# A change to a kernel

A Trainium2 kernel in raw Bass. Each change is traced through the code before it is run; then its result is given, and at the end why.

## The inputs

From the reference program:

~~~python
D_MODEL = 1024
BATCH = 1
SEQ = 1024
DEPTH = 2
DEC_BATCH = 8
DEC_SEQ = 8
PAST_LEN = 512
PAGE_SIZE = 128
N_EVEN = (DEPTH + 1) // 2
N_ODD = DEPTH // 2
N_HEADS = 8
HEAD_DIM = 64
N_KV_HEADS = 2
KV_GROUP = N_HEADS // N_KV_HEADS
D_ATTN = N_HEADS * HEAD_DIM
D_KV = N_KV_HEADS * HEAD_DIM
N_IDX_HEADS = 8
D_IDX = 64
TOPK_MAX = 256
Q_BLOCK = 128
ROPE_THETA = 10000.0
POOL_WINDOWS = (2, 4, 8, 16)
N_POOL_GROUPS = 4
D_POOL = D_MODEL // 2
D_POOL_GROUP = D_POOL // N_POOL_GROUPS
POOL_BUF = 15
D_IN_EVEN = D_ATTN + 2 * D_KV + N_IDX_HEADS * D_IDX + D_IDX + N_IDX_HEADS + D_POOL
D_OUT_EVEN = D_ATTN + D_POOL
D_SGU = D_MODEL
N_SGU_HEADS = 8
D_SGU_HEAD = D_SGU // N_SGU_HEADS
CHUNK = 128
D_FF = -(-8 * D_MODEL // (3 * 256)) * 256
EPS = 1e-6
kernel_name = 'hybrid_dsa_pool_gmlp_decode_step'
_drawn_inputs = setup_inputs
def setup_inputs(seed: int = 0) -> dict:
    key = jax.random.key(seed)
    ks = jax.random.split(key, 32)
    f32 = jnp.float32
    n_pages = PAST_LEN // PAGE_SIZE
    n_pool = (DEC_BATCH * n_pages * 5) // 4
    def nrm(k, shape, scale=1.0):
        return scale * jax.random.normal(k, shape, f32)
    def gain(k, shape):
        return 1.0 + 0.05 * jax.random.normal(k, shape, f32)
    page_table = jax.random.permutation(ks[6], n_pool)[:DEC_BATCH * n_pages].reshape(DEC_BATCH, n_pages).astype(jnp.int32)
    return {
        'x_prompt': nrm(ks[0], (BATCH, SEQ, D_MODEL)),
        'x_sample': nrm(ks[1], (DEC_BATCH, DEC_SEQ, D_MODEL)),
        'cache_k': nrm(ks[2], (N_EVEN, n_pool, PAGE_SIZE, N_KV_HEADS, HEAD_DIM)),
        'cache_v': nrm(ks[3], (N_EVEN, n_pool, PAGE_SIZE, N_KV_HEADS, HEAD_DIM)),
        'cache_idx_k': nrm(ks[4], (N_EVEN, n_pool, PAGE_SIZE, D_IDX)),
        'state_pool': nrm(ks[5], (N_EVEN, DEC_BATCH, POOL_BUF, D_POOL)),
        'page_table': page_table,
        'norm_mix_pre': gain(ks[7], (DEPTH, D_MODEL)),
        'norm_mix_post': gain(ks[8], (DEPTH, D_MODEL)),
        'norm_ffn_pre': gain(ks[9], (DEPTH, D_MODEL)),
        'norm_ffn_post': gain(ks[10], (DEPTH, D_MODEL)),
        'w_in_even': nrm(ks[11], (N_EVEN, D_MODEL, D_IN_EVEN), D_MODEL ** -0.5),
        'w_out_even': nrm(ks[12], (N_EVEN, D_OUT_EVEN, D_MODEL), D_OUT_EVEN ** -0.5),
        'w_pool_group': nrm(ks[13], (N_EVEN, N_POOL_GROUPS, D_POOL_GROUP, D_POOL_GROUP), D_POOL_GROUP ** -0.5),
        'pool_scale': gain(ks[14], (N_EVEN, D_POOL)),
        'w_in_odd': nrm(ks[15], (N_ODD, D_MODEL, 2 * D_SGU), D_MODEL ** -0.5),
        'sgu_norm_g': gain(ks[16], (N_ODD, D_SGU)),
        'sgu_norm_b': nrm(ks[17], (N_ODD, D_SGU), 0.02),
        'w_spatial': nrm(ks[18], (N_ODD, N_SGU_HEADS, CHUNK, CHUNK), CHUNK ** -0.5),
        'b_spatial': gain(ks[19], (N_ODD, N_SGU_HEADS, CHUNK)),
        'w_out_odd': nrm(ks[20], (N_ODD, D_SGU, D_MODEL), D_SGU ** -0.5),
        'w_ffn_gate_up': nrm(ks[21], (DEPTH, D_MODEL, 2 * D_FF), D_MODEL ** -0.5),
        'w_ffn_down': nrm(ks[22], (DEPTH, D_FF, D_MODEL), D_FF ** -0.5),
    }
def setup_inputs(seed=0):
    import zlib
    import numpy as np
    out = dict(_drawn_inputs(seed))
    spreads = {}
    factors = {'sgu_norm_b': 2.881}
    for name, (base, spread) in spreads.items():
        noise = np.random.default_rng([zlib.crc32(name.encode()), seed]).standard_normal(out[name].shape)
        drawn = base * np.exp(spread * noise) if base else spread * noise
        out[name] = __import__('jax').numpy.asarray(drawn.astype(out[name].dtype))
    for name, factor in factors.items():
        out[name] = (out[name] * factor).astype(out[name].dtype)
    return out
~~~

## The kernel

This version passes the check below. Parts that the changes do not touch are left out, as marked.

~~~python
from contextlib import ExitStack
import numpy as np
import concourse.bass as bass
from concourse import mybir
F32 = mybir.dt.float32
F32R = mybir.dt.float32r
BF16 = mybir.dt.bfloat16
I32 = mybir.dt.int32
ALU = mybir.AluOpType
ACT = mybir.ActivationFunctionType
AX = mybir.AxisListType
ds = bass.ds
P = 128
D = 1024
NB = D // P
SEQ = 1024
DB, DT = 8, 8
NS = DB * DT
PAST = 512
PAGE = 128
NPG = PAST // PAGE
HEADS, HD = 8, 64
FF = 2816
FH = FF // P // 2
# ... lines 25 to 33 left out
CHOSEN, INVALID, DUMMY, SPLITTER = -3.0e38, -1.0e38, -2.9e38, -2.0e38
MASK = 1.0e30
# ... lines 36 to 57 left out
    inv = np.zeros((P, 64))
# ... lines 59 to 70 left out
    half = HD // 2
# ... lines 72 to 78 left out
    def __init__(self, name, g, kt, iters, nd, free, layer=0, half=0):
        self.name, self.g, self.kt, self.iters, self.nd, self.free = name, g, kt, iters, nd, free
        self.layer, self.half = layer, half
# ... lines 82 to 86 left out
def phases():
    out = [Phase("in", 0, 8, 8, 2, "aa"), Phase("in", 1, 8, 8, 2, "aa")]
    def channel(g, layer):
        for h in range(2):
            out.append(Phase("gu", g, 8, FH, 2, "dd", layer, h))
            out.append(Phase("dn", g, FH, 4, 2, "aa" if h == 0 else "dd", layer, h))
# ... lines 93 to 104 left out
    for ph in out:
        ph.c0, ph.win = chunk, list(win)
        ph.base = {k: v for k, v in freed.items()}
        ph.prev = [(prev.free[p], freed[prev.free[p], p]) if prev else None for p in (0, 1)]
        ph.hb = FH * gus + 1
        gus += ph.name == "gu"
        ph.off = chunk % 2
# ... lines 112 to 116 left out
        ph.end = {k: v for k, v in freed.items()}
# ... lines 118 to 129 left out
def build_kernel(nc, ins, outs):
    ph_list = phases()
    by = {(q.name, q.g, q.layer, q.half): q for q in ph_list}
    def phase(name, g, layer=0, half=0):
        return by[name, g, layer, half]
    with ExitStack() as ctx:
        start = (nc.sbuf_base + 63) // 64 * 64
        cursor = [start]
        def place(name, shape, dt, at=None):
            size = 2 if dt == BF16 else 4
            n = size * int(np.prod(shape[1:]))
            if at is None:
                at = cursor[0]
                cursor[0] = (at + n + 31) // 32 * 32
                assert cursor[0] <= nc.sbuf_usable_end, (name, cursor[0], nc.sbuf_usable_end)
            return nc.alloc_sbuf_tensor_at(name, shape, dt, offset=at), at
        X, x_at = place("resid", [P, NB, T[1]], F32)
        AR, a_at = place("act_split", [P, 2, NB, T[1]], F32R)
        HR, h_at = place("hidden_split", [P, 2, FH, T[1]], F32R)
        Y, y_at = place("mixed", [P, NB, T[1]], F32)
        WR, _ = place("w_raw", [P, 2, FH * P], F32)
# ... lines 151 to 157 stand in the diff
        SA, sa_at = place("scores0", [P, 896], F32)
        SQ, sq_at = place("squares", [P, 2, T[1]], F32)
        TT, tt_at = place("temps", [P, 2, T[1]], F32)
        SS, _ = place("square_sums", [P, 5 * P], F32)
        RT, _ = place("root_rstd", [P, 2, 5], F32)
        CT, ct_at = place("constants", [P, NKEEP], F32)
        GC, _ = place("gains", [P, 84], F32)
        IDB, _ = place("ident_bf16", [P, P], BF16)
        MCB, _ = place("causal_bf16", [P, P], BF16)
        IWT, _ = place("idx_weights_t", [8, NS], F32)
        M8, _ = place("top8", [P, 5, 8], F32)
        NSUM, _ = place("square_totals", [P, 4], F32)
        MX, _ = place("row_stats", [P, 4, 16], F32)
        PGT, _ = place("pages", [1, DB * NPG], I32)
        T16, _ = place("first_windows", [P, 16], F32)
        ZERO, _ = place("zero_columns", [P, 16], F32)
        RB1, eb_at = place("root_of_input1", [P, T[1]], F32)
        EB, _ = place("spread_bf16", [NS, DB, NS], BF16, eb_at)
        def over(name, shape, dt, base, words):
            return place(name, shape, dt, base + 4 * words)[0]
# ... lines 178 to 212 left out
        R = [over("relu_short", [P, 2, 512], F32, h_at, 10624), over("relu", [P, 2, SEQ], F32, y_at, 0)]
        SQX = [over("squares_even", [P, 512], F32, sa_at, 0), over("squares_odd", [P, 512], F32, sb_at, 2816)]
        SQS = over("squares_sample", [P, NB, NS], F32, sb_at, 1664)
# ... lines 216 to 229 stand in the diff
            KP.append(over(f"key_pages{q}", [P, PGRP, P], F32, *kat))
            VP.append(over(f"value_pages{q}", [P, PGRP, P], F32, *vat))
        QZ = over("queries_sample", [P, DB, NS], F32, h_at, 0)
        KTB = over("page_keys_t", [P, 2, PAST], F32, h_at, 512)
        PRS = over("probs_sample", [NS, 2, KCOL], F32, h_at, 1536)
        PTS = over("probs_sample_t", [P, 2, 5 * NS], F32, h_at, 2688)
        MKS = over("mask_sample", [NS, KCOL], BF16, h_at, 3328)
        ZN = over("z_rows", [P, 5, D], F32, h_at, 0)
# ... lines 238 to 248 left out
        PS = ctx.enter_context(nc.psum_tensor("psum", [P, 8, 512], F32))
# ... lines 250 to 252 left out
        x_dram = nc.dram_tensor("resid_spill", [P, NB, T[1]], F32, kind="Internal").ap()
# ... lines 254 to 260 left out
        def S(name):
            if name not in sems:
                sems[name] = ctx.enter_context(nc.semaphore(name))
            return sems[name]
# ... lines 265 to 305 left out
        def norm_at(g, s):
            return 2 + post_at(g, s)
# ... lines 308 to 336 left out
        GAIN_POST = ((G_MIX_POST, 0), (G_FFN_POST, 0), (G_MIX_POST, 1), (G_FFN_POST, 1))
        GAIN_PRE = ((G_FFN_PRE, 0), (G_MIX_PRE, 1), (G_FFN_PRE, 1))
# ... lines 339 to 351 left out
        def kbase(t, kv):
# ... lines 353 to 358 stand in the diff
            return PR_LONG[hh % RING // 4][:, hh % 4, :]
        def items(g):
            out = [("qk", 4 * g, h, 0) for h in range(4)]
            last, done = 4 * g + 3, None
            for t in range(4 * g, 4 * g + 4):
                for kv in range(2):
# ... lines 365 to 376 left out
                    done = ("o", t, kv, 0)
# ... lines 378 to 392 left out
        def _(sp):
# ... lines 394 to 440 left out
            def head(ph):
                load_chunk(ph, 0, ph.off)
                load_chunk(ph, 0, 1 - ph.off)
            def some(ph, first, last):
                for i in range(first, last):
                    load_chunk(ph, i, 0)
                    load_chunk(ph, i, 1)
            def rest(ph, first=1):
                with sp.Fori(first, ph.iters) as i:
                    load_chunk(ph, i, 0)
                    load_chunk(ph, i, 1)
# ... lines 452 to 529 left out
            def first_queries(g):
                if g == 0:
                    sp.wait_ge(S("rope_out"), 20)
                    for b in range(2):
                        sp.wait_ge(S(f"q_out{b}"), 64)
                else:
                    sp.wait_ge(S("h_lo"), 2 * FH + 1)
                sp.dma_start(QR[:], q_dram[g, :, :, 0:P]).then_inc(S("q_in"), 16)
            def next_queries(g, k):
                sp.wait_ge(S("qst_lo"), 2 * (4 * g + k))
                sp.dma_start(QR[:], q_dram[g, :, :, P * k:P * k + P]).then_inc(S("q_in"), 16)
            def attend(g):
# ... lines 542 to 544 left out
                else:
                    sp.wait_ge(S("w_used"), phase("gu", 0, 0, 1).c0 + 2 * FH)
# ... lines 547 to 550 left out
                if g:
                    key_value_pages(0)
                    sp.wait_ge(S("mk"), 6)
                    key_value_pages(1)
                    sp.wait_ge(S("qst_lo"), 16)
                    sp.dma_start(QR[:, :, 0:NS], q_dram[1, :, :, 512:T[1]]).then_inc(S("q_in"), 16)
# ... lines 557 to 563 stand in the diff
                    sp.wait_ge(S("pvs_mm"), 2)
                    sp.dma_start(YH[:], y0_dram).then_inc(S("first_in"), 16)
            def store_resid(s):
                sp.wait_ge(S("x_new"), 8 * pre_at(0, s) + 8)
                if s == 0:
                    sp.dma_start(x0_dram, X[:, :, 0:T[0]]).then_inc(S("x0_out"), 16)
                elif s == 1:
                    sp.dma_start(x0_dram, XH[:]).then_inc(S("x0_out"), 16)
                else:
                    for q in range(2):
                        sp.dma_start(x0_dram[:, 4 * q:4 * q + 4, :], XT[q][:]).then_inc(S("x0_out"), 16)
# ... lines 575 to 580 left out
            def spatial_weights(g):
                if g:
                    sp.wait_ge(S("w_used"), phase("dn", 0, 1, 1).c0 + 8)
# ... lines 584 to 611 left out
            def channel(g, layer, halves_=(0, 1)):
                for half in halves_:
                    for name in ("gu", "dn"):
                        q = phase(name, g, layer, half)
                        head(q)
                        rest(q)
            def gated(g):
# ... lines 619 to 642 left out
                for q in range(2):
                    sp.dma_start(XT[q][:], x0_dram[:, 4 * q:4 * q + 4, :]).then_inc(S("first_in"), 16)
# ... lines 645 to 653 left out
            rest(phase("out", 0))
            ph = phase("gu", 0, 0, 0)
            head(ph)
            some(ph, 1, 3)
            store_resid(0)
# ... lines 659 to 669 stand in the diff
            gated(0)
            ph = phase("gu", 1, 0, 0)
            head(ph)
            some(ph, 1, 7)
# ... lines 674 to 684 left out
            sp.wait_ge(S("w_used"), phase("gu", 0, 1, 1).c0 + 2 * FH)
# ... lines 686 to 702 left out
        def _(pe):
# ... lines 704 to 739 left out
            def first_pair(ph, split, m=None, pre=None, root_at=None):
# ... lines 741 to 769 left out
                first, second = ((WH, a_hi), (WL, a_hi)), ((WH, a_lo),)
# ... lines 771 to 842 left out
            def down(ph):
                def ready(k):
                    if k == 0:
                        pe.wait_ge(S("h_lo"), ph.hb - 1)
                    if k == FH - 1:
                        pe.wait_ge(S("h_lo"), ph.hb)
                with pe.Fori(0, ph.iters) as i:
                    chunk(ph, i, 0, h_hi, h_lo, ready)
                    chunk(ph, i, 1, h_hi, h_lo)
# ... lines 852 to 914 left out
            def in_stage(g):
                ph = phase("in", g)
                c0, off = 512 * g, ph.off
# ... lines 918 to 1053 left out
            def attend(g):
                for kind, t, z, kk in items(g):
                    kc = kbase(t, z) + kk
                    if kind == "qk":
                        h, hh, x = z, 8 * t + z, logits_bank(t, z)
                        n = P * (t + 1)
                        k = 1 if n <= 512 else 2
# ... lines 1061 to 1068 stand in the diff
                            for p in (0, 1):
                                pe.wait_ge(S(f"free_d{p}"), phase("dn", 0, 0, 1).end["d", p])
# ... lines 1071 to 1085 stand in the diff
                            pe.wait_ge(S("p_norm"), 8 * t + 4 * z + 4)
                        wait(pe, S("pt_lo"), kc - 1)
                        for j in range(4):
                            mm = pe.transpose(PS[:, 4 + kc % 2, P * j:P * j + P], probs(8 * t + 4 * z + j)[:, P * kk:P * kk + P], IDENT)
                        mm.then_inc(S("p_tr"), 1)
# ... lines 1091 to 1155 left out
            def gate(g):
# ... lines 1157 to 1173 left out
                def turn(k):
                    x = k % 2
                    _, lo, w = tiles(g)[k]
# ... lines 1177 to 1226 left out
            def turned_rows(src, k, bank, first, last):
                _, lo, w = tiles(1)[k]
# ... lines 1229 to 1238 left out
            def last_rows():
                ph, mp, q = phase("dn", 1, 1, 1), norm_at(1, 3), 8 * post_at(1, 3)
# ... lines 1241 to 1246 left out
                pe.wait_ge(S("sq_p"), 8 * mp + NB)
# ... lines 1248 to 1251 left out
                for k in range(1, 5):
# ... lines 1253 to 1256 left out
                    if k == 4:
                        pe.wait_ge(S("y_cp"), 14)
                    turned_rows(Y, k, LAST_BANK[k], 0, NB).then_inc(S("y_ps"), 1)
            def first_resid(k):
                if k == 0:
                    pe.wait_ge(S("first_in"), 96)
                    pe.wait_ge(S("rb"), pre_at(1, 1) + 1)
                else:
                    pe.wait_ge(S("y_cp"), 2 * k - 1)
                for n in range(NB):
                    mm = pe.transpose(PS[:, 4 + n // 4, P * (n % 4):P * (n % 4) + P], XG[:, n, P * k:P * k + P], IDENT)
# ... lines 1268 to 1346 left out
        def _(act):
# ... lines 1348 to 1351 left out
            def loop(ph, take, early=False, unrolled=0, aside=None):
                def body(i, last, made=False):
                    for p in (0, 1):
                        wait(act, S("w_used"), ph.c0 + 2 * i + p + 1)
                        if made and p == 0:
                            pass
                        elif not last:
                            hi_part(ph, i + 1, p)
                        elif ph.next:
                            hi_part(ph.next, 0, p)
                        take(i, p)
                        if aside and isinstance(i, int):
                            aside(2 * i + p)
                if early:
                    body(0, False, True)
                for i in range(unrolled):
                    body(i, i == ph.iters - 1)
                if unrolled == ph.iters:
                    return
                if aside:
                    aside(None)
                with act.Fori(1 if early else unrolled, ph.iters - 1) as i:
                    body(i, False)
                body(ph.iters - 1, True)
# ... lines 1376 to 1390 left out
            def hidden_block(g, s, n):
                m = 8 * pre_at(g, s)
                base, layer = GAIN_PRE[s]
# ... lines 1394 to 1552 left out
            def index_sample(q):
                b, step = divmod(q, 4)
                if step == 0:
                    act.wait_ge(S("ikt_ps"), b + 1)
                    wait(act, S("rel_mm"), b if b > 1 else 0)
                    act.activation(IKTB[b % 2][:], PS[:, 0, :], ACT.Copy).then_inc(S("ikt_cp"), 1)
# ... lines 1559 to 1562 left out
                    act.activation(flat(RN[:]), PS[0:NS, 2, :], ACT.Relu, scale=HD ** -0.5).then_inc(S("rs"), 1)
                if step == 3:
# ... lines 1565 to 1588 stand in the diff
                    act.wait_ge(S("qz0"), 2)
                src = QR[:, :, 0:NS].rearrange("p j (b t) -> p j b t", b=DB)
                dst = QZ[:].rearrange("p b (a j t) -> p a j b t", a=2, j=4)
                act.activation(dst[0:64, 0, j], src[0:64, j], ACT.Copy)
                ins_ = act.activation(dst[64:128, 1, j], src[64:128, j], ACT.Copy)
                if j == 3:
                    ins_.then_inc(S("qz"), 1)
            def attend(g):
                def exponentials(t, z):
                    hh = 8 * t + z
                    act.wait_ge(S("mx"), hh + 1)
                    if t % 4:
                        act.wait_ge(S("p_tr"), kbase(t - 1, z // 4) + t)
                    act.activation(cut(probs(hh)[:, 0:P * (t + 1)], t), logits(t, z), ACT.Exp,
                                   bias=MX[:, 0, hh % 16:hh % 16 + 1], scale=-1.0,
                                   accum_out=MX[:, 2, hh % 16:hh % 16 + 1]).then_inc(S("exp"), 1)
# ... lines 1605 to 1610 left out
                for kind, t, z, kk in items(g):
                    if late and (kind == "qk" or kind == "tr" and kk == 0):
                        exponentials(*late.pop())
                    if kind == "qk":
                        if z == 4 and t % 4 < 3:
                            queries(t + 1, 0)
# ... lines 1617 to 1624 stand in the diff
                        act.wait_ge(S("p_tr"), kc + 1)
                        wait(act, S("pv_mm"), kc - 1)
                        act.activation(PT[:, kc % 2, 0, :], PS[:, 4 + kc % 2, :], ACT.Copy).then_inc(S("pt_hi"), 1)
# ... lines 1628 to 1631 left out
                    elif kind == "o":
                        act.wait_ge(S("pv_mm"), kbase(t, z) + t + 1)
                        at = slice(P * (t - 4 * g), P * (t - 4 * g) + P)
                        act.activation(AR[64 * z:64 * z + 64, 0, 0:4, at],
                                       PS[64 * z:64 * z + 64, 6 + z, :].rearrange("p (j q) -> p j q", j=4), ACT.Copy).then_inc(S("o_hi"), 1)
# ... lines 1637 to 1664 left out
            def out_like(ph, mp, aside=None):
                g = ph.g
                def take(i, p):
                    n = 2 * i + p
                    wait(act, S("ss_p"), 7 * mp + n - 1)
                    act.activation(hv(SQ[:, p, 0:T[g]], g), lin(p, g), ACT.Square).then_inc(S("sq_p"), 1)
                    act.activation(hv(flat(Y[:, ds(n, 1), 0:T[g]]), g), lin(p, g), ACT.Copy).then_inc(S(f"free_a{p}"), 1)
                loop(ph, take, unrolled=ph.iters if aside else 0, aside=aside)
            def gate_up(ph, early=False, aside=None):
                g = ph.g
                def take(i, p):
# ... lines 1676 to 1678 left out
                    else:
                        wait(act, S("free_d1"), ph.base["d", 1] + i + 1)
# ... lines 1681 to 1687 stand in the diff
                def second(i, p):
                    n = 2 * i + p
                    wait(act, S(f"free_d{p}"), ph.base["d", p] + i + 1)
                    wait(act, S("ss_p"), 7 * mp + n - 1)
                    act.activation(SQ[:, p, 0:T[g]], flat(Y[:, ds(n, 1), 0:T[g]]), ACT.Square).then_inc(S("sq_p"), 1)
                def last(i, p):
                    n = 2 * i + p
                    second(i, p)
                    act.wait_ge(S("sq_p"), 8 * mp + n + 1)
                    dst = Y[:, n, 0:T[g]] if g else YG[:, n, :]
                    act.activation(dst, Y[:, n, 0:T[g]], ACT.Identity, scale=gain(G_FFN_POST, 1, n)).then_inc(S("x_t"), 1)
                if ph.half:
                    warm(ACT.Sqrt)
                if ph.half == 0 and (g, ph.layer) in ((1, 0), (0, 1)):
                    act.wait_ge(S("a_lo"), 8 * a_at_(*((0, 2) if g else (1, 1))) + 8)
                if ph.half and ph.layer == 0 and g:
                    act.wait_ge(S("ss_x"), 8 * hid(0, 2) + 8)
                if ph.half and ph.layer and g == 0:
                    act.wait_ge(S("ss_x"), 8 * hid(1, 1) + 8)
# ... lines 1707 to 1713 stand in the diff
                    return
                e = 0 if g == 0 else 1
                m = pre_at(g, s)
                base, layer = GAIN_PRE[s]
                for n in range(NB):
                    act.wait_ge(S("x_new"), 8 * m + n + 1)
                    act.activation(AR[:, 0, n, 0:T[g]], X[:, n, 0:T[g]], ACT.Identity, scale=gain(base, layer, n)).then_inc(S("a_hi"), 1)
                    act.activation(Y[:, n, 0:T[g]], X[:, n, 0:T[g]], ACT.Identity, scale=gain(base, layer, n)).then_inc(S("z_in"), 1)
# ... lines 1722 to 1727 left out
                    act.activation(odd_square(n, g) if n % 2 else even_square(n, g), X[:, n, 0:T[g]], ACT.Square).then_inc(S("sq_m"), 1)
# ... lines 1729 to 1849 left out
            def channel_aside(g, s):
                at = GU_AT[1 - g]
                def aside(c):
                    if c is None:
                        if (g, s) == (0, 2):
                            act.wait_ge(S("x0_out"), 64)
# ... lines 1856 to 1866 left out
            out_like(phase("out", 0), norm_at(0, 0))
            post(0, 0)
# ... lines 1869 to 1875 stand in the diff
            attend_sample()
            warm(ACT.Sqrt)
# ... lines 1878 to 1903 left out
        def _(pool):
# ... lines 1905 to 1907 left out
                pool.tensor_tensor(WL[:, p, 0:n], WR[:, p, 0:n], WH[:, p, 0:n].bitcast(F32), ALU.subtract).then_inc(S("w_lo"), 1)
            def loop(ph, aside=None):
                if aside:
                    for local in range(8):
                        if local < 6:
                            lo_part(ph, local // 2 + 1, local % 2)
                        else:
                            lo_part(ph.next, 0, local % 2)
                        aside(local)
                    return
                with pool.Fori(0, ph.iters - 1) as i:
                    lo_part(ph, i + 1, 0)
                    lo_part(ph, i + 1, 1)
                if ph.next:
                    lo_part(ph.next, 0, 0)
                    lo_part(ph.next, 0, 1)
# ... lines 1924 to 1983 left out
            def index(g):
                ph = phase("in", g)
                pool.wait_ge(S("rope_t2"), 10 * g + 10)
                pool.wait_ge(S("w_lo"), ph.c0 + 16)
                for u, t in zip(IDX_U[g], IDX_T[g]):
                    at = slice(P * (t - 4 * g), P * (t - 4 * g) + P)
                    for half in range(2):
                        r, o = slice(64 * half, 64 * half + 64), slice(64 - 64 * half, 128 - 64 * half)
                        pool.wait_ge(S("iq_hi"), 2 * u + half + 1)
                        pool.tensor_tensor(IQS[o, u % 2, 4 * half:4 * half + 4, :], IQ[r, :, at],
                                           IQS[r, u % 2, 4 * half:4 * half + 4, :].bitcast(F32), ALU.subtract).then_inc(S("iq_lo"), 1)
# ... lines 1995 to 1997 left out
                else:
# ... lines 1999 to 2030 stand in the diff
                    split_keys(0)
                    lo_part(phase("out", 0), 0, phase("in", 1).slot(14))
                for kind, t, z, kk in items(g):
                    if kind != "qk":
                        continue
                    hh = 8 * t + z
                    if t == 4 and z < 4:
                        continue
                    wait(pool, S("p_norm"), hh)
# ... lines 2040 to 2043 left out
                    pool.wait_ge(S("inv"), hh + 1)
                    pr = probs(hh)[:, 0:P * (t + 1)]
                    pool.tensor_tensor(pr, pr, MX[:, 3, hh % 16:hh % 16 + 1].to_broadcast([P, P * (t + 1)]), ALU.mult).then_inc(S("p_norm"), 1)
# ... lines 2047 to 2058 left out
            index(1)
            def channel(g, layer, aside=None):
# ... lines 2061 to 2067 stand in the diff
                    pool.memset(WS8[:], 0.0).then_inc(S("ws8_zero"), 1)
                    loop(phase("v", 1))
# ... lines 2070 to 2101 left out
        def _(dve):
# ... lines 2103 to 2319 left out
            def index(g):
# ... lines 2321 to 2330 left out
                for u, t in zip(IDX_U[g], IDX_T[g]):
# ... lines 2332 to 2336 left out
                    for h in range(8):
                        hh = 8 * u + h
# ... lines 2339 to 2369 left out
            def mask(t):
                if t >= 2:
                    if t < 4:
                        assert small_done[0] >= (2 * LOW - 1, SMALL)[t - 2]
# ... lines 2374 to 2383 stand in the diff
                    c = slice(hh % 16, hh % 16 + 1)
                    dve.reciprocal(MX[:, 3, c], MX[:, 2, c]).then_inc(S("inv"), 1)
                    if 32 <= hh < 36:
                        dve.wait_ge(S("inv"), hh + 1)
                        dve.wait_ge(S("p_norm"), hh)
                        pr = probs(hh)[:, 0:5 * P]
                        dve.tensor_scalar(pr, pr, MX[:, 3, c], None, ALU.mult).then_inc(S("p_norm"), 1)
                def keys_lo(kv):
# ... lines 2392 to 2405 stand in the diff
                    if kind == "tr" and kk == 0:
                        for q, _ in pending:
# ... lines 2408 to 2411 left out
                    if kind == "qk":
                        hh = 8 * t + z
                        dve.wait_ge(S("qk_mm"), hh + 1)
                        c = slice(hh % 16, hh % 16 + 1)
                        axes = AX.X if t < 4 else AX.XY
                        src = logits(t, z)
                        if t < 4:
                            src = src.rearrange("p c n -> p (c n)")
# ... lines 2420 to 2426 stand in the diff
                        if hh == 1:
                            keys_lo(1)
                        if hh == 3:
                            index_sample()
                    elif kind == "tr":
                        kc = kbase(t, z) + kk
# ... lines 2433 to 2439 stand in the diff
                    elif kind == "o":
                        dve.wait_ge(S("o_hi"), 2 * t + z + 1)
                        r = slice(64 * z, 64 * z + 64)
                        at = slice(P * (t - 4 * g), P * (t - 4 * g) + P)
                        dve.tensor_tensor(AR[r, 1, 0:4, at], PS[r, 6 + z, :].rearrange("p (j q) -> p j q", j=4),
                                          AR[r, 0, 0:4, at].bitcast(F32), ALU.subtract).then_inc(S("o_lo"), 1)
# ... lines 2446 to 2449 left out
            def attend_sample():
                for b in range(DB):
                    dve.wait_ge(S("qks_mm"), b + 1)
                    dve.tensor_reduce(MX[0:NS, 0, b:b + 1], PSF[0:NS, 1024 * (b % 2):1024 * (b % 2) + KCOL], AX.X, ALU.min).then_inc(S("mx"), 1)
# ... lines 2454 to 2467 left out
            def last_square(g, s):
                mp = norm_at(g, s)
                dve.wait_ge(S("sq_p"), 8 * mp + NB)
                dve.wait_ge(S("ss_p"), 7 * mp + 7)
                dve.tensor_tensor(SS[:, 0:T[g]], SS[:, 0:T[g]], SQ[:, 1, 0:T[g]], ALU.add).then_inc(S("ss_full"), 1)
            def hidden_update(g, s, n):
                q, m = 8 * post_at(g, s), 8 * pre_at(g, s)
                base, layer = GAIN_POST[s]
                if n == 0:
                    ph = post_phase(g, s)
                    dve.wait_ge(S("n_b"), spread_at("post", g, s) + 1)
                    for p in (0, 1):
                        dve.wait_ge(S(f"free_{ph.free[p]}{p}"), ph.end[ph.free[p], p])
                    if (g, s) == (1, 0):
                        dve.wait_ge(S("first_in"), 48)
                    if (g, s) == (0, 1):
                        dve.wait_ge(S("first_in"), 48)
                    if (g, s) == (0, 2):
                        dve.wait_ge(S("first_in"), 80)
                else:
                    dve.wait_ge(S("x_new"), m + n)
                dve.tensor_tensor(scaled(g), hv(y_home(g, s, n), g), hv(spread(g), g), ALU.mult).then_inc(S("x_t"), 1)
                dve.wait_ge(S("x_t"), q + n + 1)
                x = hv(x_home(g, s, n), g)
                dve.scalar_tensor_tensor(out=x, in0=scaled(g), scalar=gain(base, layer, n), in1=x,
# ... lines 2493 to 2501 left out
            def out_like(ph, g, s, rounds=None, aside=None):
                mp = norm_at(g, s)
# ... lines 2504 to 2558 left out
            def down(ph, s, rounds=None, first=None):
                g = ph.g
                if ph.half == 0:
                    if rounds:
                        for n in rounds:
                            for _ in range(n):
                                top_round(big, first)
                                first += 1
                    return
                mp, z = norm_at(g, s), z_at(g, s)
                dve.wait_ge(S("n_sum"), sums_before(g, s))
                sum_zero(z)
                def total(n, p):
                    wait(dve, S("w_used"), ph.c0 + n + 1)
                    y = hv(flat(Y[:, ds(n, 1), 0:T[g]]), g)
                    dve.tensor_tensor(y, lin(p, g), y, ALU.add).then_inc(S(f"free_d{p}"), 1)
                def both(i):
                    for p in (0, 1):
                        total(2 * i + p, p)
                        add_square(mp, 2 * i + p, p, g, z)
                if rounds:
                    for i in range(ph.iters - 1):
                        both(i)
# ... lines 2582 to 2587 stand in the diff
                total(NB - 2, 0)
                add_square(mp, NB - 2, 0, g, z)
                total(NB - 1, 1)
# ... lines 2591 to 2598 left out
            def post(g, s):
# ... lines 2600 to 2613 left out
                base, layer = GAIN_POST[s]
# ... lines 2615 to 2853 left out
~~~

## The check

Each version is built for the chip and then run in the instruction-level simulator with its race detector on. The run must end, and the outputs must be finite and agree with the reference within bounds. A version can fail by a data race, a semaphore race, a deadlock, NaN or inf, wrong values, a read of memory that it has not written, or a refusal by the build. The simulator fills memory that was never written with NaN and refuses most reads of bytes that still belong to an earlier tile. The race detector takes semaphore waits and drains, with what follows from them, as order. Queue order serves between TensorE's matmuls and transposes, except in the row-tile case below; on another engine it does not order a compute instruction's write after an earlier compute instruction's read, whatever the distance. It also counts as data races, when nothing orders them, two engines on one PSUM bank and 32-partition quadrant, reads included; two matmuls from different row tiles of one tiling mode into one bank and quadrant; and two Pool instructions in which different Q7 cores both read or both write the same 16 partitions, the cores being counted from each operand's start partition. A wait on an engine's compute instruction covers its earlier compute instructions. Most reads of SBUF or PSUM bytes last written under another tensor's name are refused, padding included.

## Change 1, to the kernel above

~~~diff
--- before.py
+++ after.py
@@ -151,7 +151,7 @@
         WH, _ = place("w_hi", [P, 2, FH * P], F32R)
         WL, _ = place("w_lo", [P, 2, FH * P], F32R)
         KT, kt_at = place("keys_t", [P, SEQ + NS], F32)
-        IKT, _ = place("idx_keys_t", [P, SEQ + NS], F32)
+        IKT, ikt_at = place("idx_keys_t", [P, SEQ + NS], F32)
         VN, _ = place("values", [P, 9, P], F32)
         IW, _ = place("idx_weights", [P, 9, 8], F32)
         SB, sb_at = place("scores1", [P, 3328 + KCOL + 8], F32)
@@ -216,14 +216,15 @@
         RN = over("relu_new", [NS, DB, NS], F32, a_at, 4096)
         MS = over("head_mix", [NS, DB, NS], F32, a_at, 5120)
         RS = over("relu_sample", [NS, 2, PAST], F32, a_at, 5632)
-        KS = over("keys_split", [P, 2, 2, SEQ], F32R, h_at, 0)
+        KS = [over("keys_split0", [P, 2, 2, SEQ], F32R, h_at, 0), over("keys_split1", [P, 2, 2, SEQ], F32R, x_at, 0)]
         VS = over("values_split", [P, 2, 8, P], F32R, h_at, 4096)
-        QST = over("queries_split", [P, 8, P], F32R, h_at, 6144)
+        QST = [over("queries_split0", [P, 8, P], F32R, h_at, 6144), over("queries_split1", [P, 8, P], F32R, ikt_at, 0)]
         PT = over("probs_t", [P, 2, 2, 512], F32R, h_at, 7168)
-        MK = over("mask", [P, 2, SEQ], BF16, h_at, 9216)
+        MK = [over("mask_even", [P, SEQ], BF16, h_at, 9216), over("mask_odd", [P, SEQ], BF16, h_at, 9728)]
+        MK_LONG = over("mask_even_long", [P, SEQ], BF16, x_at, 4096)
         QR = over("queries_tile", [P, 4, P], F32, tt_at, 0)
         PR_SHORT = over("probs_short", [P, RING, 512], F32, y_at, 0)
-        PR_LONG = [over("probs_long_a", [P, 4, SEQ], F32, y_at, 0), over("probs_long_b", [P, 4, SEQ], F32, x_at, 0)]
+        PR_LONG = [over("probs_long_a", [P, 4, SEQ], F32, h_at, 0), over("probs_long_b", [P, 4, SEQ], F32, y_at, 0)]
         KP, VP = [], []
         for q, (kat, vat) in enumerate((((h_at, 10240), (h_at, 11264)), ((sb_at, 0), (sb_at, 1024)),
                                         ((sb_at, 2048), (sq_at, 0)), ((y_at, 2048), (y_at, 3072)))):
@@ -353,6 +354,8 @@
             return sum(2 * (u + 1) for u in range(t)) + kv * (t + 1)
         LOW = P * 3 // 8 - TOPK_P // 8
         SMALL = LOW + TOPK_P // 8
+        def mask_of(t):
+            return MK_LONG if t in (4, 6) else MK[t % 2]
         def probs(hh):
             if hh < 32:
                 return PR_SHORT[:, hh % RING, :]
@@ -557,7 +560,7 @@
                     key_value_pages(2)
                     sp.wait_ge(S("p_tr"), kbase(7, 1))
                     key_value_pages(3)
-                    sp.wait_ge(S("p_tr"), kbase(8, 0))
+                    sp.wait_ge(S("qk_mm"), 64)
                     sp.dma_start(X[:], x_dram).then_inc(S("first_in"), 16)
                     sp.wait_ge(S("pv_mm"), kbase(8, 0))
                     sp.dma_start(XH[:], x0_dram).then_inc(S("first_in"), 16)
@@ -659,11 +662,16 @@
             rest(ph, 3)
             head(phase("dn", 0, 0, 0))
             rest(phase("dn", 0, 0, 0))
-            channel(0, 0, (1,))
+            head(phase("gu", 0, 0, 1))
+            rest(phase("gu", 0, 0, 1))
+            ph = phase("dn", 0, 0, 1)
+            head(ph)
+            some(ph, 1, 2)
+            first_queries(1)
+            rest(ph, 2)
             store_mixed(((0, 4), (4, 6)))
             head(phase("out", 1))
             store_mixed(((6, 7), (7, 8)))
-            first_queries(1)
             next_queries(1, 1)
             attend(1)
             rest(phase("out", 1))
@@ -1061,8 +1069,6 @@
                         w = n // k
                         if t == 4 * g and h % 4 == 0:
                             pe.wait_ge(S("ks_lo"), 4 * g + h // 2 + 2)
-                        if t == 5 and h % 4 == 0:
-                            pe.wait_ge(S("ks_lo"), 8 + h // 2 + 2)
                         pe.wait_ge(S("qst_lo"), 2 * t + h // 4 + 1)
                         wait(pe, S("exp"), hh - 3 if 1 <= t < 4 and hh >= 10 else hh - 1)
                         if g and t == 4 and h < 2:
@@ -1071,15 +1077,15 @@
                         if t >= 2:
                             pe.wait_ge(S("mk"), t - 1)
                             for b in range(k):
-                                pe.matmul(PS[:, x + b, 0:w], IDB[:], MK[:, t % 2, b * w:b * w + w], start=True, stop=False)
+                                pe.matmul(PS[:, x + b, 0:w], IDB[:], mask_of(t)[:, b * w:b * w + w], start=True, stop=False)
                         for part in range(2):
                             for b in range(k):
-                                mm = pe.matmul(PS[:, x + b, 0:w], QST[:, h, :], KS[:, h // 4, part, b * w:b * w + w],
+                                mm = pe.matmul(PS[:, x + b, 0:w], QST[g][:, h, :], KS[g][:, h // 4, part, b * w:b * w + w],
                                                start=t < 2 and part == 0, stop=t >= 2 and part == 1)
                         if t < 2:
                             mm = pe.matmul(PS[:, x, P * t:P * t + P], IDB[:], MCB[:], start=False, stop=True)
                         mm.then_inc(S("qk_mm"), 1)
-                        if g and t == 4 and z == 1:
+                        if g and t == 4 and z == 3:
                             hidden_post(0, 1)
                     elif kind == "tr":
                         if kk == 0:
@@ -1565,24 +1571,31 @@
                     act.wait_ge(S("rel_mm"), b + 2)
                     wait(act, S("mix_mm"), b if b > 1 else 0)
                     act.activation(RS[:, b % 2, :], PS[0:NS, 2, :], ACT.Relu, scale=HD ** -0.5).then_inc(S("rs"), 1)
+            def keys(g, kv):
+                n = 512 * (g + 1)
+                for r in range(2):
+                    act.activation(KS[g][64 * r:64 * r + 64, kv, 0, 0:n], KT[64 * kv:64 * kv + 64, 0:n], ACT.Copy).then_inc(S("ks_hi"), 1)
+            def keys_aside(c):
+                if c == 0:
+                    act.wait_ge(S("x0_out"), 16)
+                if c in (0, 1):
+                    keys(1, c)
+                if c in (3, 4):
+                    queries(4, c - 3)
             def split_keys(g):
-                n = 512 * (g + 1)
                 if g:
                     act.wait_ge(S("w_used"), phase("dn", 0, 0, 1).c0 + 8)
                 else:
                     act.wait_ge(S("iqz"), 2)
-                for kv in range(2):
-                    for r in range(2):
-                        act.activation(KS[64 * r:64 * r + 64, kv, 0, 0:n], KT[64 * kv:64 * kv + 64, 0:n], ACT.Copy).then_inc(S("ks_hi"), 1)
-                    if g:
-                        queries(4, kv)
+                    keys(0, 0)
+                    keys(0, 1)
                 act.activation(VS[:, 0, 0:4 * (g + 1), :], VN[:, 0:4 * (g + 1), :], ACT.Copy).then_inc(S("ks_hi"), 1)
             def queries(t, half):
                 r = slice(64 * half, 64 * half + 64)
                 act.wait_ge(S("q_in"), 16 * (t + 1))
                 if t:
                     act.wait_ge(S("qk_mm"), 8 * (t - 1) + 4 * half + 4)
-                act.activation(QST[r, 4 * half:4 * half + 4, :], QR[r, :, :], ACT.Copy).then_inc(S("qst_hi"), 1)
+                act.activation(QST[t // 4][r, 4 * half:4 * half + 4, :], QR[r, :, :], ACT.Copy).then_inc(S("qst_hi"), 1)
             def heads_of_sample(j):
                 if j == 0:
                     act.wait_ge(S("q_in"), 16 * 9)
@@ -1617,8 +1630,7 @@
                         if z == 0 and t % 4 > 0:
                             queries(t, 1)
                         late = [(t, z)]
-                        if g and t == 4 and z == 0:
-                            act.wait_ge(S("x0_out"), 16)
+                        if g and t == 4 and z == 4:
                             act.wait_ge(S("y0_out"), 64)
                     elif kind == "tr":
                         kc = kbase(t, z) + kk
@@ -1681,7 +1693,7 @@
                         act.activation(flat(HR[:, 0, ds(i, 1), 0:T[g]]), TT[:, 1, 0:T[g]], ACT.Copy).then_inc(S("h_hi"), 1)
                 warm(ACT.Silu)
                 loop(ph, take, early, GU_PAIRS[g] if aside else 0, aside)
-            def down(ph, mp):
+            def down(ph, mp, aside=None):
                 g = ph.g
                 def first(i, p):
                     act.activation(hv(flat(Y[:, ds(2 * i + p, 1), 0:T[g]]), g), lin(p, g), ACT.Copy).then_inc(S(f"free_a{p}"), 1)
@@ -1707,7 +1719,7 @@
                 if ph.layer and ph.half:
                     loop(ph, last, unrolled=ph.iters)
                 else:
-                    loop(ph, second if ph.half else first)
+                    loop(ph, second if ph.half else first, unrolled=ph.iters if aside else 0, aside=aside)
             def post(g, s):
                 root(r_at("post", g, s), g)
                 if s == 3:
@@ -1869,7 +1881,7 @@
             gate_up(phase("gu", 0, 0, 0), True)
             down(phase("dn", 0, 0, 0), norm_at(0, 1))
             gate_up(phase("gu", 0, 0, 1))
-            down(phase("dn", 0, 0, 1), norm_at(0, 1))
+            down(phase("dn", 0, 0, 1), norm_at(0, 1), keys_aside)
             split_keys(1)
             warm(ACT.Exp)
             attend(1)
@@ -1999,32 +2011,28 @@
                     queries(0, 0)
                     queries(0, 1)
             def split_keys(g):
-                n = 512 * (g + 1)
-                if g:
-                    pool.wait_ge(S("w_lo"), phase("out", g).c0 + 2)
-                    for kv in range(2):
-                        keys_lo(kv, slice(0, 5 * P), 4 + 2 * kv)
-                        queries(4, kv)
                 pool.wait_ge(S("ks_hi"), 5 * g + 5)
                 pool.tensor_tensor(VS[:, 1, 0:4 * (g + 1), :], VN[:, 0:4 * (g + 1), :], VS[:, 0, 0:4 * (g + 1), :].bitcast(F32),
                                    ALU.subtract).then_inc(S("vs_lo"), 1)
                 pool.wait_ge(S("vs_lo"), g + 1)
-                if g:
-                    keys_lo(0, slice(5 * P, n), 8)
-                    pool.wait_ge(S("p_norm"), 36)
-                    keys_lo(1, slice(5 * P, n), 10)
-            def keys_lo(kv, columns, done):
+            def keys_lo(kv):
                 src = slice(64 * kv, 64 * kv + 64)
                 pool.wait_ge(S("ks_hi"), 5 + 2 * kv + 2)
                 for r in range(2):
-                    pool.tensor_tensor(KS[64 * r:64 * r + 64, kv, 1, columns], KT[src, columns],
-                                       KS[src, kv, 0, columns].bitcast(F32), ALU.subtract).then_inc(S("ks_lo"), 1)
-                    pool.wait_ge(S("ks_lo"), done + r + 1)
+                    pool.tensor_tensor(KS[1][64 * r:64 * r + 64, kv, 1, :], KT[src, 0:SEQ],
+                                       KS[1][src, kv, 0, :].bitcast(F32), ALU.subtract).then_inc(S("ks_lo"), 1)
+                    pool.wait_ge(S("ks_lo"), 4 + 2 * kv + r + 1)
+            def keys_aside(c):
+                pool.wait_ge(S("w_lo"), phase("dn", 0, 0, 1).c0 + c + 3)
+                if c in (1, 3):
+                    keys_lo(c // 2)
+                if c in (4, 5):
+                    queries(4, c - 4)
             def queries(t, half):
                 r, o = slice(64 * half, 64 * half + 64), slice(64 - 64 * half, 128 - 64 * half)
                 pool.wait_ge(S("qst_hi"), 2 * t + half + 1)
-                pool.tensor_tensor(QST[o, 4 * half:4 * half + 4, :], QR[r, :, :],
-                                   QST[r, 4 * half:4 * half + 4, :].bitcast(F32), ALU.subtract).then_inc(S("qst_lo"), 1)
+                pool.tensor_tensor(QST[t // 4][o, 4 * half:4 * half + 4, :], QR[r, :, :],
+                                   QST[t // 4][r, 4 * half:4 * half + 4, :].bitcast(F32), ALU.subtract).then_inc(S("qst_lo"), 1)
                 pool.wait_ge(S("qst_lo"), 2 * t + half + 1)
             def attend(g):
                 if g == 0:
@@ -2061,7 +2069,7 @@
                 gated_loop(phase("gu", g, layer, 0), aside)
                 loop(phase("dn", g, layer, 0))
                 gated_loop(phase("gu", g, layer, 1))
-                loop(phase("dn", g, layer, 1))
+                loop(phase("dn", g, layer, 1), None if g or layer else keys_aside)
             def gated(g):
                 if g:
                     pool.wait_ge(S("w_used"), phase("dn", 0, 1, 1).c0 + 8)
@@ -2374,10 +2382,11 @@
                         dve.wait_ge(S("top"), 2 * small_done[0])
                     if t == 4:
                         dve.wait_ge(S("top"), 2 * (SMALL + 17 + 32))
-                    if t >= 4:
+                        dve.wait_ge(S("x0_out"), 16)
+                    if t > 4:
                         dve.wait_ge(S("qk_mm"), 8 * (t - 1))
                     src, cmp = (score(2)[:, ::-1], ALU.is_le) if t == 2 else (score(t), ALU.is_gt)
-                    dve.tensor_scalar(MK[:, t % 2, 0:P * (t + 1)], src, SPLITTER, MASK, cmp, ALU.mult).then_inc(S("mk"), 1)
+                    dve.tensor_scalar(mask_of(t)[:, 0:P * (t + 1)], src, SPLITTER, MASK, cmp, ALU.mult).then_inc(S("mk"), 1)
             def attend(g):
                 def invert(hh):
                     dve.wait_ge(S("exp"), hh + 1)
@@ -2392,14 +2401,13 @@
                     src = slice(64 * kv, 64 * kv + 64)
                     dve.wait_ge(S("ks_hi"), 2 * kv + 2)
                     for r in range(2):
-                        dve.tensor_tensor(KS[64 * r:64 * r + 64, kv, 1, 0:512], KT[src, 0:512],
-                                          KS[src, kv, 0, 0:512].bitcast(F32), ALU.subtract).then_inc(S("ks_lo"), 1)
+                        dve.tensor_tensor(KS[0][64 * r:64 * r + 64, kv, 1, 0:512], KT[src, 0:512],
+                                          KS[0][src, kv, 0, 0:512].bitcast(F32), ALU.subtract).then_inc(S("ks_lo"), 1)
                 if g == 0:
                     small(1)
                     keys_lo(0)
                 else:
                     dve.wait_ge(S("w_used"), phase("dn", 0, 0, 1).c0 + 8)
-                    mask(4)
                 pending, step = [], 0
                 LAG = 2
                 for kind, t, z, kk in items(g):
@@ -2420,7 +2428,7 @@
                         dve.tensor_reduce(MX[:, 0, c], src, axes, ALU.min).then_inc(S("mx"), 1)
                         if z == 4 and t % 4 < 3:
                             mask(t + 1)
-                        if hh == 33:
+                        if hh == 35:
                             dve.wait_ge(S("n_sum"), r_at("post", 0, 1) + 1)
                             dve.tensor_copy(NSUM[:], PS[:, 7, 0:8].rearrange("p (k a) -> p k a", a=2)[:, :, 0]).then_inc(S("ns_cp"), 1)
                         pending.append((hh, step))
@@ -2433,7 +2441,7 @@
                         dve.wait_ge(S("pt_hi"), kc + 1)
                         dve.tensor_tensor(PT[:, kc % 2, 1, :], PS[:, 4 + kc % 2, :], PT[:, kc % 2, 0, :].bitcast(F32), ALU.subtract).then_inc(S("pt_lo"), 1)
                         if (t, z, kk) == (7, 1, 1):
-                            dve.wait_ge(S("qk_mm"), 64)
+                            dve.wait_ge(S("p_tr"), kbase(7, 1))
                             dve.memset(QZ[:], 0.0).then_inc(S("qz0"), 1)
                         if (t, z, kk) == (7, 1, 5):
                             dve.tensor_scalar(MKS[:], SCS[:, 0:KCOL], SPLITTER, MASK, ALU.is_gt, ALU.mult).then_inc(S("mks"), 1)
@@ -2582,6 +2590,7 @@
                         for _ in range(rounds[i]):
                             top_round(big, first)
                             first += 1
+                    mask(4)
                 else:
                     with dve.Fori(0, ph.iters - 1) as i:
                         both(i)
~~~

### Trace

1. The diff, in order.
 - IKT's address is kept as `ikt_at`.
 - KS becomes two tensors, at h_at word 0 and x_at word 0. QST becomes two, at h_at 6144 and ikt_at 0. MK is split by parity, and MK_LONG is added at x_at 4096. PR_LONG moves from Y and X to H and Y.
 - `mask_of(t)` is added.
 - SP: the X reload waits for qk_mm 64 instead of p_tr kbase(8,0). `first_queries(1)` moves into the "dn" 0,0,1 weight loads.
 - PE: the t==5 ks_lo wait goes. Operands are renamed, and `hidden_post(0, 1)` moves from z==1 to z==3.
 - ACT: `keys_aside` runs in the down loop, and the waits at t==4 are trimmed.
 - Pool: keys_lo and queries(4) move into the "dn" loop.
 - DVE: mask(4) moves into down. The mask wait narrows, the NSUM copy moves to hh 35, and the QZ memset waits on p_tr kbase(7,1).

2. Sizes in words. T[1] is 512+64=576, since `q_dram[1, :, :, 512:T[1]]` holds NS=64 columns. X holds 8*576=4608 words. KS[1] takes 2*2*1024=4096, and MK_LONG takes 1024 bf16, or 512 words, at 4096..4608. That fills X exactly. QST[1] takes 8*128=1024 words of IKT, which has 1088. PR_LONG[0] takes 4096 words at h_at 0..4096, exactly where KS[0] lay. PR_LONG[1] takes 4096 of Y's 4608. H is 2*11*576=12672 words. VS at 4096..6144, PT at 7168..9216 and MK at 9216..10240 all lie clear of PR_LONG[0]. KP[0] starts at 10240, also clear. No space total changes.

3. Is X dead when keys(1,·) writes it? ACT's c==0 waits `S("x0_out") >= 16`, which `store_resid(0)` raises after copying X[:, :, 0:T[0]] to x0_dram. The post update that wrote X at s=0 precedes the store through x_new. ACT's gate-up early part also reads X (the a_hi, z_in and squares loop). Those reads are ACT's own, and queue order does not cover a write after an earlier read. However, the later w_used waits that ACT performs during gu and dn follow from those instructions. By c==0 of dn half 1, ACT has waited w_used for dn phase 1, whose matmuls consumed gu results. The closing chain passes through the incs of ACT's own activations (sq_m, a_hi), consumed by other engines. That closes keys(1).

4. Does the group-1 X survive? X is reloaded by `sp.dma_start(X[:], x_dram)` after qk_mm 64. x_dram is the spill of the group-1 input and does not depend on X now. The old wait p_tr kbase(8,0) protected PR_LONG[1] in X; the new one protects KS[1], last read by qk of t=7. MK_LONG is read by t=4 and 6, earlier. DVE's writes of MK_LONG precede through mk. ACT and Pool reads of KS[1] precede through ks_lo. This closes.

5. ACT keys_aside in program order. `loop(..., unrolled=ph.iters, aside)` runs body(i) for i 0..3, and dn has iters 4, so c=0..7. At c=0 ACT does keys(1,0), at c=1 keys(1,1), at c=3 queries(4,0) and at c=4 queries(4,1). The ks_hi counts follow: group 0 gives 2+2+1=5, keys(1,0) brings 7, keys(1,1) brings 9, VS brings 10. Pool waits 5+2kv+2 = 7, 9, then `5*g+5` = 10. These match. The `unrolled == ph.iters` return happens after body(3, True), so ph.next is handled.

6. Pool aside. For an 8-chunk loop, local=0..5 does lo_part of chunk local+2, and 6 and 7 the next phase. At c it waits w_lo c0+c+3. Before the phase c0+2 parts are done, and after local=c the count is c0+c+3. This matches. keys_lo(0) runs at c=1 and keys_lo(1) at c=3, with queries at 4 and 5. Deadlock? At Pool c=1 the wait is ks_hi 7, which ACT raises at its c=0 after w_used c0+1, hi parts and take(0). ACT's c=0 needs w_lo for chunk 0 only, done in the prior phase. At Pool c=3 the wait is ks_hi 9, from ACT c=1, which needs chunk 1; that is done too. Pool c=4 needs qst_hi 9 from ACT c=3, which needs w_used for chunk 3, whose w_lo exists by Pool local=1. Pool c=5 needs ACT c=4, chunk 4, made at local=2. No cycle through these.

7. queries(4): ACT waits q_in 16*5=80. SP's `some(ph,1,2)` loads chunks 2 and 3, then first_queries(1) issues, then rest from 2. first_queries(1) waits `S("h_lo") >= 2*FH+1`, which was also used before. FH=11, so this is 23. hb for the second gu: gus is 0 for gu 0 half 0, so hb=1 there, 12 for its dn if gus is incremented at gu. Each gu gives 11 and base 1, so after gu half 1 h_lo is 23. The wait therefore means gu half 1 has ended, and TT is free of its temps. SP waiting there blocks the loads of chunks 4..7 of dn and what stands behind them. Gu half 1 finishing needs the hi/lo parts of dn's chunks 0 and 1 at most, and those loads are in head. No hang. Prior-phase ACT readings of TT were done through h_hi and h_lo.

8. QR is read by ACT at c=3 and Pool at c=4,5. next_queries(1,1) waits qst_lo 2*(4+1)=10, covering both Pool reads and, through qst_hi, ACT's. TT is not used by dn; SQ is. The channel phase that reuses TT starts later.

9. QST[1] lies over IKT. IKT's last readers are ACT's copy and DVE's subtract into IKS and the sample index use. `index_sample` uses IKTB, filled from PS, while new index keys at columns SEQ..SEQ+NS may be read from IKT in the sample part of index(1), well before. QST[1] ends at word 1024, short of those columns 1024..1088 anyway. The IKT scores feed masks through the top rounds; the matmuls precede the w_used that ACT waits for at c=3. That closes the write. Does the sample query DMA read QST? No: `heads_of_sample` reads QR.

10. queries(4) on ACT also waits qk_mm 8*3+4z+4 = 28, 32, both group 0. Fine. queries(5,0) waits qk_mm 36 before overwriting the first half of QST[1]. Fine.

11. mask(4) in down: placed in the `if rounds:` branch after the loop over i. `down` is called with rounds for which phases? The half 0 branch returns before. If another half-1 call passed rounds, mask(4) would recur, and mk would overcount. `t == 4` asserts top 2*(SMALL+17+32), the end of the big rounds; LOW=48-TOPK_P//8 scale suggests the rounds belong to group 0 layer 0 only. The callers are left out, so only the single use is supported by the one score(4).. set. The wait x0_out 16 orders MK_LONG's write after the store. DVE's own reads of X in the post update were waited through x_new by the SP store.

12. Are scores complete for mask 5? mask(5) runs at t=4, z=4 with wait qk_mm 32, writing MK[1], last read by t=3: qk_mm 32 covers it. mask(6) writes MK_LONG, with wait qk_mm 40, covering t=4. mask(7) writes MK[1] with wait 48, covering t=5. mask(4) has no qk wait, and MK_LONG has no earlier reader.

13. H is the risk: HR holds hidden values for dn half 1 while KS[0] is dead, and MK, VS and PT live in H during attend(1). MK[1] at 9728 is first written at hh 36, after dn's w_used wait. PR_LONG[0] at h_at 0 is written by exponentials of hh 32..35, after w_used c0+8. RING: `probs` uses `hh % RING // 4`; for hh=32 with RING 8 this is PR_LONG[0], in H, and hh 36..39 use Y.

14. Y: PR_LONG[1] is written from z=4 of t=4. Y holds dn output stored by store_mixed; ACT waits `y0_out` 64 at item qk z==4. The exponential for z=3 runs before: `late` is popped at the start of the `tr` item with kk == 0 that stands ahead of the z=4 item, and exponentials(4,3) writes H. The four store pieces give 64. Good. The DVE in-place normalisation at hh 32..35 is in H too.

15. QZ sits at h_at 0 (512 words), now under PR_LONG[0]. The memset waits p_tr kbase(7,1), at item (7,1,1). The last PR_LONG[0] use is hh=56..59 (t=7, z=0..3), read by the transposes of kv=0, ending at kbase(7,1). KTB at 512..1536, PRS 1536..2688, PTS 2688.. and MKS ..3328 likewise sit under PR_LONG[0]; MKS is written at (7,1,5) by DVE, after the same wait. ZN and XT follow later. Name changes are writes before reads. The ACT writes of QZ wait on qz0.

16. hidden_post(0,1) at z==3 and NSUM at hh 35: bank 7 is read before PV, and r_at order holds. The next PE use of bank 7 waits ns_cp in left-out lines; PE's z==3 emission follows qk_mm 36, and DVE's hh==35 waits qk_mm 36 then n_sum. ACT's root for post(0,1) depends on ns_cp and its position is left out. If it were fixed to hh 33 ACT would wait for ns_cp from hh 35 before issuing exp 34: PE's qk of hh 35 waits `exp` 34, meaning exp of hh 33 only. The printed lines do not show such a wait.

17. PE ks_lo: at t=4, waits for h=0 are 4+0+2=6 and for h=4 8. Pool raises 4 by group 0, then 6, 8. Removal of the t==5 wait is sound since all 1024 columns are written at once.

18. VS at group 1: the w_used wait in split_keys stays. The removed Pool wait w_lo out.c0+2 is subsumed by ks_hi 10.

19. The riskiest new access is KS[1] over X during dn; `act.wait_ge(S("x0_out"), 16)` closes it. The forecast is a pass, with some risk in left-out lines.

Verdict before the run: it passes the check (chance of passing: 69 in 100).

### Result

The version failed with a data race.

~~~text
RaceCondition: Single-core race (core 0)
WRITE(key_pages3_143) without proper synchronization with prior op WRITE(probs_long_b_136) which is Pool instruction #286, but this WRITE is only synchronized with Pool instructions through #283. The current op is SDMA packets on HWDGE queue of SP (qSPDynamicHW) engines 0,1,2,3,4,5,6,7,8,9,10,11,12,13,14,15 (#385 on engine 0).
Prior Instruction I-15164 :  PL TensorTensor wait:S[inv]>=63 out=[dt.float32@probs_long_b_136_set+2048:[[4096, 128], [1, 1024]]] in=[dt.float32@probs_long_b_136_set+2048:[[4096, 128], [1, 1024]], dt.float32@row_stats_73_set+62:[[64, 128], [0, 1024]]] op=AluOpType.mult  update:S[p_norm]++1
Current Instruction I-1129 :  SP DMACopy out=[dt.float32@key_pages3_143_set:R[SP_tmp_1123][[1024, 128], [1, 128]], R64[SP_bcreg0_lo:SP_bcreg0_hi]] in=[dt.float32@in_cache_k_set:R[SP_tmp_1127][[128, 128], [1, 128]], R64[SP_bcreg0_lo:SP_bcreg0_hi]] queue=qSPDynamicHW mode=Copy oob_is_err=True cce_op=AluOpType.bypass single_packet=False ant_dge_precooked=True  update:S[pages_in3]+=16
~~~

## Trying a fix

SP's page load writes `key_pages3` over bytes that Pool instruction #286 wrote in `probs_long_b`. That instruction waits inv 63, so it normalises hh 62. Offset 2048 is its slot in `PR_LONG[1]`, which the change moved to Y. `KP[3]` and `VP[3]` occupy Y from 2048 and 3072, the slots of hh 62 and 63. SP still waits p_tr `kbase(7, 1)` = 56 + 8 = 64. Those transposes follow p_norm 56 + 4 = 60, hence Pool #283, hh 59. The wait was right while Y held `PR_LONG[0]`, read by kv 0; the new `PR_LONG` line swaps the halves. The load must follow the last kv 1 transpose, p_tr `kbase(8, 0)` = 72. Mending SP's wait keeps the new placement. `QZ` and `MKS`, in H, correctly need only 64.

~~~diff
--- before.py
+++ after.py
@@ -559,5 +559,5 @@
                     sp.dma_start(QR[:, :, 0:NS], q_dram[1, :, :, 512:T[1]]).then_inc(S("q_in"), 16)
                     key_value_pages(2)
-                    sp.wait_ge(S("p_tr"), kbase(7, 1))
+                    sp.wait_ge(S("p_tr"), kbase(8, 0))
                     key_value_pages(3)
                     sp.wait_ge(S("qk_mm"), 64)
~~~

A count of 72 comes after every transpose of t=7, and PE waited p_norm 64 before those of kv 1, so all writes and reads of `PR_LONG[1]` precede both page loads. No total changes. SP waits longer, but the X reload stood behind the same count before the change, so a deadlock is unlikely. What remains is a fault that the first one hid in the sample part, where overlays of H and Y rest on left-out lines. Chance of passing: 79 in 100.

The patched version passed the check.

The run confirms that p_tr `kbase(8, 0)` orders the page load after the last use of `PR_LONG[1]`, and it shows no second fault in the simulator; the patched version was not run on a chip. The patch cures the fault. It gives up an overlap of `key_value_pages(3)` with the kv 1 transposes, and the X reload's earlier `qk_mm` 64, since SP now stands at p_tr 72 first. Moving that reload ahead of the page load might restore it, untested.

## Why change 1 failed

The rule that decides the case, two unordered writes to the same bytes, is the check's. The word "swaps" in the try is loose: the new `PR_LONG` line moves `PR_LONG[0]` from Y to H and `PR_LONG[1]` from X to Y.

A chip could be harmed too: the Trainium skill's DMA page says that any semaphore wait for a DMA happens on the issuing sequencer before dispatch, and the failing version's wait covers neither Pool's later heads nor the kv=1 transposes. Either side's data can be lost.

The trace in hindsight. Step 2 is where it went wrong. Of the page buffers it compared only `KP[0]` with the moved probabilities, and passed `PR_LONG[1] takes 4096 of Y's 4608` without listing other tenants of Y.

Step 14 followed Y's new use at its beginning, `y0_out` 64, but not at its end. Step 4 saw that the old `p_tr` kbase(8,0) wait had guarded `PR_LONG[1]` in X, yet did not ask what now guards it in Y.

Step 15 had the needed arithmetic: it found that kbase(7,1) ends the use of `PR_LONG[0]`. It did not apply that result to the SP line just above the edited wait.

Step 19's choice of riskiest access, `KS[1]` over X, missed the moved buffer's unchanged neighbour. Step 15 also lists MKS as ending at 3328; it starts there. Step 17 credits Pool with the first four `ks_lo` counts; DVE's `keys_lo` raises those, and Pool only the next four. Step 18 calls the removed `w_lo` wait subsumed by `ks_hi` 10, but no printed line makes that count wait for Pool's parts of the "out" phase. Step 3 places the loop that reads X in gate-up; it stands in ACT's `post`. Step 4 speaks of ACT reads of `KS[1]`, which the printed ACT lines only write. Step 8 omits that ACT also reads `QR` at c=4. The reported race turns on none of these slips.

To carry over. When overlaid buffers move to new base addresses, list every other tensor that overlaps the bytes they now take and recheck each wait, unchanged ones included, that guards it against the buffer now living there, at the end of its life as well as the start.
